# A change to a kernel

A Trainium2 kernel in Tile. Each change is traced through the code before it is run; then its result is given, and at the end why.

## The reference

~~~python
import math
import jax, jax.numpy as jnp
from jax import lax
import numpy as np
D_MODEL = 1024
BATCH = 1
SEQ = 512
DEPTH = 2
HEAD_DIM = 64
A_GROUPS = ((128, 1), (512, 4), (2048, 16))
A_HEADS_PER_GROUP = 4
A_HEADS = A_HEADS_PER_GROUP * len(A_GROUPS)
A_WIDTH = A_HEADS * HEAD_DIM
B_HEADS = D_MODEL // HEAD_DIM
B_WIDTH = B_HEADS * HEAD_DIM
N_A = DEPTH // 2
N_B = DEPTH - N_A
D_FF = 2816
CONV_W = 3
ROPE_DIM = HEAD_DIM // 4
ROPE_THETA = 500000.0
BLK = 128
EPS = 1e-6
NEG = -1e30
kernel_name = "yoco_dilated_fox_convffn_trunk"
def rms_norm(x, g):
    x32 = x.astype(jnp.float32)
    y = x32 * lax.rsqrt(jnp.mean(x32 * x32, axis=-1, keepdims=True) + EPS)
    return (y * g.astype(jnp.float32)).astype(x.dtype)
def rope_tables(T):
    pos = jnp.arange(T, dtype=jnp.float32)
    inv = ROPE_THETA ** (-jnp.arange(0, ROPE_DIM, 2, dtype=jnp.float32) / ROPE_DIM)
    ang = pos[:, None] * inv[None, :]
    return jnp.cos(ang), jnp.sin(ang)
def apply_rope(t, cos, sin):
    half = ROPE_DIM // 2
    c = cos[None, :, None, :].astype(t.dtype)
    s = sin[None, :, None, :].astype(t.dtype)
    x1 = t[..., :half]
    x2 = t[..., half:ROPE_DIM]
    return jnp.concatenate([x1 * c - x2 * s, x2 * c + x1 * s, t[..., ROPE_DIM:]], axis=-1)
def banded_attention(q, k, v, n_back):
    N, L, H, D = q.shape
    nb = L // BLK
    qb = q.reshape(N, nb, BLK, H, D)
    kb = k.reshape(N, nb, BLK, H, D)
    vb = v.reshape(N, nb, BLK, H, D)
    def with_prev(t):
        prev = jnp.pad(t[:, :-1], ((0, 0), (1, 0), (0, 0), (0, 0), (0, 0)))
        return jnp.concatenate([prev, t], axis=2)
    kc, vc = with_prev(kb), with_prev(vb)
    s = jnp.einsum('nbqhd,nbkhd->nbhqk', qb, kc).astype(jnp.float32) * (D ** -0.5)
    rel = (jnp.arange(BLK)[:, None] + BLK) - jnp.arange(2 * BLK)[None, :]
    band = (rel >= 0) & (rel <= n_back)
    has_prev = (jnp.arange(nb)[:, None, None] > 0) | (jnp.arange(2 * BLK)[None, None, :] >= BLK)
    mask = band[None] & has_prev
    s = jnp.where(mask[None, :, None], s, NEG)
    m = jnp.max(s, axis=-1, keepdims=True)
    p = jnp.exp(s - m)
    l = jnp.sum(p, axis=-1, keepdims=True)
    o = jnp.einsum('nbhqk,nbkhd->nbqhd', (p / l).astype(v.dtype), vc)
    lse = (m + jnp.log(l))[..., 0]
    return o.reshape(N, L, H, D), lse.transpose(0, 1, 3, 2).reshape(N, L, H)
def dilated_mixer(xn, w_qkv, w_o, cos, sin):
    B, T, _ = xn.shape
    qkv = xn @ w_qkv
    q, k, v = jnp.split(qkv, 3, axis=-1)
    q = apply_rope(q.reshape(B, T, A_HEADS, HEAD_DIM), cos, sin)
    k = apply_rope(k.reshape(B, T, A_HEADS, HEAD_DIM), cos, sin)
    v = v.reshape(B, T, A_HEADS, HEAD_DIM)
    G = A_HEADS_PER_GROUP
    outs, lses = [], []
    for g, (window, r) in enumerate(A_GROUPS):
        L = T // r
        Lp = -(-L // BLK) * BLK
        def gather(t):
            t = t[:, :, g * G:(g + 1) * G].reshape(B, L, r, G, HEAD_DIM)
            t = t.transpose(0, 2, 1, 3, 4).reshape(B * r, L, G, HEAD_DIM)
            return jnp.pad(t, ((0, 0), (0, Lp - L), (0, 0), (0, 0)))
        o, lse = banded_attention(gather(q), gather(k), gather(v), window // r)
        o = o[:, :L].reshape(B, r, L, G, HEAD_DIM).transpose(0, 2, 1, 3, 4).reshape(B, T, G, HEAD_DIM)
        lse = lse[:, :L].reshape(B, r, L, G).transpose(0, 2, 1, 3).reshape(B, T, G)
        outs.append(o)
        lses.append(lse)
    alpha = jax.nn.softmax(jnp.stack(lses, axis=0), axis=0)
    o = jnp.concatenate([outs[g] * alpha[g][..., None].astype(outs[g].dtype)
                         for g in range(len(A_GROUPS))], axis=2)
    return o.reshape(B, T, A_WIDTH) @ w_o
def fox_mixer(xn, w_q, w_o, k, v, c):
    B, T, _ = xn.shape
    q = (xn @ w_q).reshape(B, T, B_HEADS, HEAD_DIM)
    c_t = c.transpose(0, 2, 1)
    scale = HEAD_DIM ** -0.5
    outs = []
    for i in range(T // BLK):
        q0, q1 = i * BLK, (i + 1) * BLK
        s = jnp.einsum('bqhd,bkhd->bhqk', q[:, q0:q1], k[:, :q1]).astype(jnp.float32) * scale
        s = s + (c_t[:, :, q0:q1, None] - c_t[:, :, None, :q1])
        causal = jnp.arange(q0, q1)[:, None] >= jnp.arange(q1)[None, :]
        s = jnp.where(causal, s, NEG)
        p = jax.nn.softmax(s, axis=-1).astype(v.dtype)
        outs.append(jnp.einsum('bhqk,bkhd->bqhd', p, v[:, :q1]))
    o = jnp.concatenate(outs, axis=1)
    return o.reshape(B, T, B_WIDTH) @ w_o
def conv_ffn(xn, w_up, cw, cb, w_down):
    a = xn @ w_up
    T = a.shape[1]
    ap = jnp.pad(a, ((0, 0), (CONV_W - 1, 0), (0, 0)))
    a = sum(ap[:, j:j + T] * cw[j] for j in range(CONV_W)) + cb
    gate, val = jnp.split(a, 2, axis=-1)
    return (jax.nn.gelu(gate, approximate=True) * val) @ w_down
def setup_inputs(seed: int = 0) -> dict:
    key = jax.random.key(seed)
    ks = jax.random.split(key, 14)
    def nrm(k, shape, fan_in):
        return jax.random.normal(k, shape, jnp.float32) * fan_in ** -0.5
    return {
        "x": jax.random.normal(ks[0], (BATCH, SEQ, D_MODEL), jnp.float32),
        "norm_gains": 1.0 + 0.05 * jax.random.normal(ks[1], (DEPTH, 4, D_MODEL), jnp.float32),
        "w_qkv_a": nrm(ks[2], (N_A, D_MODEL, 3 * A_WIDTH), D_MODEL),
        "w_o_a": nrm(ks[3], (N_A, A_WIDTH, D_MODEL), A_WIDTH),
        "w_q_b": nrm(ks[4], (N_B, D_MODEL, B_WIDTH), D_MODEL),
        "w_o_b": nrm(ks[5], (N_B, B_WIDTH, D_MODEL), B_WIDTH),
        "kv_norm": 1.0 + 0.05 * jax.random.normal(ks[6], (D_MODEL,), jnp.float32),
        "w_kvf": nrm(ks[7], (D_MODEL, 2 * B_WIDTH + B_HEADS), D_MODEL),
        "b_f": 3.0 + 0.5 * jax.random.normal(ks[8], (B_HEADS,), jnp.float32),
        "w_up": nrm(ks[9], (DEPTH, D_MODEL, 2 * D_FF), D_MODEL),
        "conv_w": nrm(ks[10], (DEPTH, CONV_W, 2 * D_FF), CONV_W),
        "conv_b": 0.01 * jax.random.normal(ks[11], (DEPTH, 2 * D_FF), jnp.float32),
        "w_down": nrm(ks[12], (DEPTH, D_FF, D_MODEL), D_FF),
    }
def reference(x, norm_gains, w_qkv_a, w_o_a, w_q_b, w_o_b, kv_norm, w_kvf, b_f,
              w_up, conv_w, conv_b, w_down):
    B, T, _ = x.shape
    cos, sin = rope_tables(T)
    h = x
    k_sh = v_sh = c_sh = None
    for l in range(DEPTH):
        g = norm_gains[l]
        if l < N_A:
            mix = dilated_mixer(rms_norm(h, g[0]), w_qkv_a[l], w_o_a[l], cos, sin)
        else:
            if l == N_A:
                kvf = rms_norm(h, kv_norm) @ w_kvf
                k_sh = kvf[..., :B_WIDTH].reshape(B, T, B_HEADS, HEAD_DIM)
                v_sh = kvf[..., B_WIDTH:2 * B_WIDTH].reshape(B, T, B_HEADS, HEAD_DIM)
                log_f = jax.nn.log_sigmoid((kvf[..., 2 * B_WIDTH:] + b_f).astype(jnp.float32))
                c_sh = jnp.cumsum(log_f, axis=1)
            j = l - N_A
            mix = fox_mixer(rms_norm(h, g[0]), w_q_b[j], w_o_b[j], k_sh, v_sh, c_sh)
        h = h + rms_norm(mix, g[1])
        f = conv_ffn(rms_norm(h, g[2]), w_up[l], conv_w[l], conv_b[l], w_down[l])
        h = h + rms_norm(f, g[3])
    return h
_drawn_inputs = setup_inputs
def setup_inputs(seed=0):
    import zlib
    import numpy as np
    out = dict(_drawn_inputs(seed))
    spreads = {}
    factors = {'conv_b': 4.734}
    for name, (base, spread) in spreads.items():
        noise = np.random.default_rng([zlib.crc32(name.encode()), seed]).standard_normal(out[name].shape)
        drawn = base * np.exp(spread * noise) if base else spread * noise
        out[name] = __import__('jax').numpy.asarray(drawn.astype(out[name].dtype))
    for name, factor in factors.items():
        out[name] = (out[name] * factor).astype(out[name].dtype)
    return out
~~~

## The kernel

This version passes the check below. Parts that the changes do not touch are left out, as marked.

~~~python
from contextlib import ExitStack
from itertools import chain
import concourse.bass as bass
import concourse.tile as tile
from concourse import mybir
from concourse.masks import make_identity
from concourse._compat import with_exitstack
F32 = mybir.dt.float32
F32R = mybir.dt.float32r
BF16 = mybir.dt.bfloat16
AF = mybir.ActivationFunctionType
ALU = mybir.AluOpType
D = 1024
T = 512
NB = 4
# ... lines 16 to 23 left out
ND = NF // 2
LAST = 3
class Weights:
    def __init__(self, nc, new_raw, new_pair, pieces):
# ... lines 28 to 31 left out
        self.n_dma = self.n_split = self.n_get = 0
    def load(self, n):
        while self.n_dma < min(n, len(self.pieces)):
            raw = self.new_raw(self.n_dma)
            for dst, src in self.pieces[self.n_dma](raw):
                self.nc.sync.dma_start(dst, src)
            self.raw[self.n_dma] = raw
            self.n_dma += 1
    def high(self, minus=False, copy=None):
        if self.n_split < len(self.pieces):
            self.load(self.n_split + 1 + self.ahead_dma)
            raw, pair = self.raw.pop(self.n_split), self.new_pair()
            if self.n_split in self.keep:
                self.keep[self.n_split] = raw
            scales = self.scales.get(self.n_split)
            if scales is None:
                (copy or self.nc.scalar.copy)(pair[:, 0], raw)
            else:
                for i, g in enumerate(scales):
                    s = slice(i * 1024 // len(scales), (i + 1) * 1024 // len(scales))
                    self.nc.scalar.activation(pair[:, 0, s], raw[:, s], AF.Identity, scale=g)
            self.half_done.append((raw, pair))
            if minus:
                self.minus()
# ... lines 56 to 58 left out
    def low(self):
        if self.half_done:
            raw, pair = self.half_done.pop()
            scales = self.scales.get(self.n_split)
            if scales is None:
                self.nc.vector.tensor_tensor(pair[:, 1], raw, pair[:, 0].bitcast(F32), ALU.subtract)
            else:
                for i, g in enumerate(scales):
                    s = slice(i * 1024 // len(scales), (i + 1) * 1024 // len(scales))
                    self.nc.vector.scalar_tensor_tensor(pair[:, 1, s], raw[:, s], g, pair[:, 0, s].bitcast(F32),
                                                        ALU.mult, ALU.subtract)
            self.ready[self.n_split] = (pair[:, 0], pair[:, 1])
            self.n_split += 1
    def take(self, k):
        self.load(self.n_split + k + self.ahead_dma)
        raws = [self.raw.pop(self.n_split + i) for i in range(k)]
        self.n_split += k
        return raws
    def low_added(self):
        if self.half_done:
            raw, pair = self.half_done.pop()
            self.nc.gpsimd.dma_start(pair[:, 1], raw, accum_op=ALU.add)
            self.ready[self.n_split] = (pair[:, 0], pair[:, 1])
            self.n_split += 1
    def high_added(self):
        self.high(True)
        self.low_added()
    def split(self, n):
        while self.n_split < min(n, len(self.pieces)):
            self.high()
            self.low()
    def get(self):
        self.n_get += 1
        self.split(self.n_get + self.ahead - 1)
        return self.ready.pop(self.n_get - 1)
@with_exitstack
def trunk_kernel(ctx, tc, x, norm_gains, w_qkv_a, w_o_a, w_q_b, w_o_b, kv_norm, w_kvf, b_f,
                 w_up, conv_w, conv_b, w_down, rope, out):
    nc = tc.nc
    act, dve, pool, pe, sp = nc.scalar, nc.vector, nc.gpsimd, nc.tensor, nc.sync
# ... lines 99 to 119 left out
    def add(f):
        pieces.append(f)
    for g in range(3):
        for s in range(4):
            def f(raw, g=g, s=s):
                v = raw.rearrange("p (k t c) -> p k t c", k=2, t=2)
                src = wqkv.rearrange("(k p) (t c) -> p k t c", p=128, c=256)
                return [(v[:, k], src[:, 2 * s + k, g:g + 4:3, :]) for k in range(2)]
# ... lines 128 to 139 left out
    dT = [tc.dram_tile([ND, 128, 2048], F32, name=f"dT{l}") for l in range(2)]
    def add_ffn(l):
# ... lines 142 to 149 left out
        for j in range(ND):
            add(lambda raw, j=j: [(raw[:, 0:512], w_down[l][j * 256:j * 256 + 128, 0:512]),
                                  (raw[:, 512:1024], dT[l][j, :, 0:512])])
            add(lambda raw, j=j: [(raw, dT[l][j, :, 512:1536])])
        add_rows(w_down[l], range(1, NF, 2))
# ... lines 155 to 171 left out
    def new_raw(n):
        if n >= 6:
            return t4([128, 1024], name="wraw")
        if n % 2 == 0:
            early.append(t8([128, 2, 1024], name="wearly"))
        return early[-1][:, n % 2]
    W = Weights(nc, new_raw, lambda: t8([128, 2, 1024], F32R, name="w"), pieces)
    W.keep.update({first_values + i: None for i in range(4)})
    ctx.enter_context(tc.manual_schedule())
    h = cst.tile([128, NB, D], F32, name="h")
    def load_x(i, *blocks):
        s = slice(i * 512, (i + 1) * 512)
        for b in blocks:
            sp.dma_start(h[:, b, s], xv[b * 128:(b + 1) * 128, s])
    def load_gain(src, name):
        t = t4([128, D], name=name)
        sp.dma_start(t, bass.AP(tensor=src.tensor, offset=src.offset, ap=[[0, 128], [1, D]]))
# ... lines 189 to 235 left out
    sp.dma_start(rp, rope)
# ... lines 237 to 241 left out
    def rstd_h(b, between=None):
# ... lines 243 to 247 left out
        if between is not None:
# ... lines 249 to 272 left out
    class Mix:
        def __init__(self, gain):
            self.gain, self.st = gain, {}
        def half(self, b, n, hf, o):
            self.part(b, n, o, H2[hf], n == 1)
# ... lines 278 to 290 left out
        def add(self, b, parts=(slice(0, D),), done=None):
# ... lines 292 to 294 left out
            for s in parts:
                dve.scalar_tensor_tensor(h[:, b, s], m[:, s], r, h[:, b, s], ALU.mult, ALU.add)
                if done is not None:
# ... lines 298 to 302 left out
    def transpose_in(b, xn, xT, between=None):
        pts = []
        for i in range(2):
# ... lines 306 to 308 left out
            pts.append(pt)
        s = slice(b * 128, b * 128 + 128)
        for i, pt in enumerate(pts):
            if i and between is not None:
# ... lines 313 to 315 left out
            dve.tensor_tensor(lo[:, :, s], pt, hi[:, :, s].bitcast(F32), ALU.subtract)
# ... lines 317 to 324 left out
    class Proj:
# ... lines 326 to 332 left out
        def step(self, kc, b, hf):
# ... lines 334 to 336 left out
            if kc == 0:
                self.banks[b, hf] = bank([128, 512], name="acc")
            mm3(self.banks[b, hf], ah[:, s], al[:, s], w[0][:, H2[hf]], w[1][:, H2[hf]], kc == 0, kc == self.KC - 1)
        def both(self, kc, b):
            if (kc, b) not in self.done:
                self.done.add((kc, b))
                for hf in range(2):
                    self.step(kc, b, hf)
        def finish(self, bd, ahead, hook=None, after={}):
            n = self.KC - self.R
            if hook is None:
                for kc in range(n):
                    for b in range(NB):
                        self.both(kc, b)
                    self.w[kc] = None
            else:
                self.weight(n - 1)
                for b in range(NB):
# ... lines 355 to 358 left out
            for b in range(NB):
                for hf in range(2):
                    for i in range(self.R):
                        if b == 0 and hf == 0:
                            W.ahead = ahead + self.R - i
                        self.step(n + i, b, hf)
                    bd.half(b, hf, hf, self.banks[b, hf])
                    if (b, hf) in after:
                        after[b, hf]()
            W.ahead = 4
    class Boundary:
# ... lines 370 to 375 left out
        def half(self, i, n, hf, o):
            b = self.order[i]
            self.mix.half(b, n, hf, o)
# ... lines 379 to 390 left out
        def transpose(self, b):
            if self.xT is None:
                self.xT = new_xT(self.name)
            transpose_in(b, self.xn.pop(b), self.xT)
    class SharedBoundary(Boundary):
# ... lines 396 to 399 left out
        def half(self, i, n, hf, o):
            b = self.order[i]
            self.mix.half(b, n, hf, o)
# ... lines 403 to 414 left out
        def transpose(self, b, later=None):
            if self.xT is None:
                self.xT = new_xT(self.name)
                self.X = [t8([128, 4, T], name=f"xf{i}") for i in range(2)]
                self.nD = tc.dram_tile([NB, 2, 128, T], F32, name="nD")
# ... lines 420 to 422 left out
            for i in range(2):
# ... lines 424 to 428 left out
                pts.append(pt)
                xfs.append(xf)
            for i, xf in enumerate(xfs):
                hi, lo = self.xT[0][i][:, :, s], self.xT[1][i][:, :, s]
                act.copy(hi, xf)
                dve.tensor_tensor(lo, xf, hi.bitcast(F32), ALU.subtract)
            if later is not None:
# ... lines 436 to 443 left out
        def sum(self, name):
            o, a, b = self.parts(name)
            dve.tensor_tensor(o, a, b, ALU.subtract)
# ... lines 447 to 454 left out
        def sum_low(self, name, added):
# ... lines 456 to 459 left out
            else:
                dve.tensor_tensor(lo, o, hi.bitcast(F32), ALU.subtract)
        def load_second(self, kc):
            if kc < KD:
                self.n[kc] = n = t2([128, NB, 128], name="nt")
                s = slice((kc % 4) * 128, (kc % 4) * 128 + 128)
                sp.dma_start(n, self.nD[:, kc // 4, :, s].rearrange("b p t -> p b t"))
        def second(self, xT, kc):
# ... lines 468 to 471 left out
            dve.scalar_tensor_tensor(lo, n, g, hi.bitcast(F32), ALU.mult, ALU.subtract)
    class Final:
# ... lines 474 to 477 left out
        def out(self, b, parts=H2):
            self.mix.add(b, parts, lambda s: sp.dma_start(outv[b * 128:(b + 1) * 128, s], h[:, b, s]))
        def half(self, i, n, hf, o):
            self.mix.half(self.order[i], n, hf, o)
# ... lines 482 to 489 left out
    def first_products(bd, n):
        bd.norm(3)
        outs = [bank([128, T], name="first") for _ in range(n)]
        ws = []
        for i, o in enumerate(outs):
            if i == 1:
                W.ahead -= 1
            ws.append(W.get())
            feat_mm(ws[i], bd.xT, o, LO)
            if i < 2:
                bd.transpose(2 + i)
            if i == 1:
                W.ahead = 2
        for w, o in zip(ws, outs):
            feat_mm(w, bd.xT, o, HI)
        return outs
    def load_conv(l):
        rows = t2([44, 4, 128], name="cv_rows")
        for j in range(3):
            sp.dma_start(rows[:, j, :], conv_w[l, j].rearrange("(c p) -> c p", p=128))
        sp.dma_start(rows[:, 3, :], conv_b[l].rearrange("(c p) -> c p", p=128))
        return rows
    def conv_columns(rows):
        pc = bank([128, 4, 44], name="cv_ps")
        for j in range(4):
            pe.transpose(pc[:, j, :], rows[:, j, :], ident[:44, :44])
        cp = sml.tile([128, 4, 44], F32, tag="conv", name="conv", bufs=1)
        dve.tensor_copy(cp, pc)
        return cp
    def down_sums(pairs, place, queue, lag, behind, steps=False):
        live, n = [], len(pairs)
        def store(i):
            l, j = pairs[i]
            for q, t in enumerate(live[i]):
                queue.dma_start(dT[l][j, :, q * 1024:q * 1024 + 1024], t)
        for i in range(n + lag + behind):
            if i < n:
                l, j = pairs[i]
                a, b = place()
                live.append((a, b))
                r = w_down[l][j * 256:j * 256 + 256, :].rearrange("(c p) d -> c p d", p=128)
                sp.dma_start(a, r[0])
                sp.dma_start(b[:, 0:512], r[1, :, 512:1024])
                sp.dma_start(b[:, 512:1024], r[1, :, 0:512])
            single = steps and i - lag == n - 1
            if single:
                store(i - lag - behind)
            if 0 <= i - lag < n:
                a, b = live[i - lag]
                a0, a1, b0, b1 = a[:, 0:512], a[:, 512:1024], b[:, 0:512], b[:, 512:1024]
                for o, p, m in ((a0, a1, a0), (a1, b0, a1), (b0, b0, a0), (b1, b1, b0)):
                    dve.tensor_tensor(o, p, m, ALU.subtract)
                    if single and o is not b1:
                        yield
# ... lines 544 to 549 stand in the diff
    def in_two():
        return [t4([128, 1024], name="dsums") for _ in range(2)]
    def ffn(l, bd, cp, nxt, ahead):
        hD = tc.dram_tile([NF, 128, T], F32, name="hD")
        sD = tc.dram_tile([ND, 128, 256], F32, name="sD")
        hc = {}
        def biased(c, banks):
            bb = t4([128, 2, T], name="bb")
            for s, ch in ((0, c), (1, NF + c)):
                act.activation(bb[:, s, :], banks[s], AF.Identity, bias=cp[:, 3, ch:ch + 1],
                               scale=cp[:, 2, ch:ch + 1])
            return bb
        def shifted(c, banks, bb, s):
            ps, ch = banks[s], s * NF + c
            for n in (1, 2):
                dve.scalar_tensor_tensor(bb[:, s, n:], ps[:, :T - n], cp[:, 2 - n, ch:ch + 1], bb[:, s, n:],
                                         ALU.mult, ALU.add)
        def taps(c, banks, between=None):
            bb = t4([128, 2, T], name="bb")
            for s, ch in ((0, c), (1, NF + c)):
                act.activation(bb[:, s, :], banks[s], AF.Identity, bias=cp[:, 3, ch:ch + 1],
                               scale=cp[:, 2, ch:ch + 1])
                shifted(c, banks, bb, s)
                if s == 0 and between is not None:
                    between()
            return bb
        gated = []
        def product():
            if gated:
                c, bb = gated.pop()
                if c - 1 in hc:
# ... lines 581 to 583 left out
        def glu(c, bb):
            act.activation(bb[:, 0, :], bb[:, 0, :], AF.Gelu_apprx_tanh)
            gated.append((c, bb))
# ... lines 587 to 591 left out
        def sums_in():
# ... lines 593 to 595 left out
            yield
            dve.tensor_tensor(v[0][:, :, LO], v[0][:, :, HI], v[0][:, :, LO], ALU.subtract)
            dve.tensor_tensor(v[0][:, :, HI], v[1][:, :, HI], v[0][:, :, HI], ALU.subtract)
            yield
            dve.tensor_tensor(v[1][:, :, HI], v[1][:, :, HI], v[0][:, :, LO], ALU.subtract)
            dve.tensor_tensor(v[1][:, :, LO], v[1][:, :, LO], v[1][:, :, HI], ALU.subtract)
            yield
            for X, src in ((XA, v[0]), (XB, v[1])):
                X += [t8([128, 4, T], F32R, name="xsh"), t8([128, 4, T], F32R, name="xsl")]
                for k in (0, 2):
                    s = slice(k, k + 2)
                    act.copy(X[0][:, s], src[:, s])
                    act.activation(X[1][:, s], src[:, s], AF.Copy, scale=-1.0)
                    pool.dma_start(X[1][:, s], src[:, s], accum_op=ALU.add)
                    yield
        W2 = {}
        def grab(more):
            W.load(W.n_split + 1)
            raw = W.raw.pop(W.n_split)
            W.n_split += 1
            W.load(W.n_split + more)
            return raw
        def prepare(p):
            first = p == PAIRS[0]
            def high(a, raw):
                w[a] = t8([128, 2, 1024], F32R, name="w")
                act.copy(w[a][:, 0], raw)
                W2[p, a] = w[a].rearrange("p s (k c) -> p s k c", k=4)
            def low(a, raw, engine=dve):
                engine.tensor_tensor(w[a][:, 1], raw, w[a][:, 0].bitcast(F32), ALU.subtract)
# ... lines 626 to 630 left out
            high("A11", ga)
            if first:
                added("A11", ga)
            yield
            if not first:
                low("A11", ga)
            yield
            va = grab(1)
            s3 = t4([128, 1024], name="wsum")
            dve.tensor_tensor(s3, ga, va, ALU.subtract)
            high("S3", s3)
            yield
            vb = grab(1)
            dve.tensor_tensor(va, va, vb, ALU.add)
            yield
            s2 = t4([128, 1024], name="wsum") if first else ga
            dve.tensor_tensor(s2, va, ga, ALU.subtract)
            high("S2", s2)
            gb = grab(1)
            high("A12", gb)
            yield
            low("S2", s2)
            low("A12", gb, dve if first else pool)
            high("S1", va)
            added("S1", va)
            W.load(W.n_split + 2)
            yield
            low("S3", s3)
            pool.tensor_tensor(gb, gb, s2, ALU.subtract)
            high("A22", vb)
            added("A22", vb)
            W.load(W.n_split + 3)
            yield
            high("S4", gb)
            added("S4", gb)
            yield
        def prepare_last():
            for added in (False, True, False, False):
                W.high(added)
                (W.low_added if added else W.low)()
                yield
            pair_sums(0)
            yield
            pair_highs(0)
            pair_sums(1)
            yield
            pair_lows(0)
            yield
# ... lines 679 to 681 left out
        def pair_load(j):
            if j < ND:
                acts[j] = k = t8([128, 1024], name="dact")
                sp.dma_start(k[:, 0:512], hD[2 * j])
                sp.dma_start(k[:, s2_], hD[2 * j + 1, :, 256:512])
        def pair_sums(j):
            pair_load(j + 1)
            k = acts[j]
            dve.tensor_tensor(k[:, s3_], k[:, a11], k[:, s1_], ALU.subtract)
            dve.tensor_tensor(k[:, s1_], k[:, s1_], k[:, s2_], ALU.add)
            dve.tensor_tensor(k[:, s2_], k[:, s1_], k[:, a11], ALU.subtract)
# ... lines 693 to 698 left out
        def pair_lows(j):
            for w, r in zip(one[j], raws.pop(j)):
                dve.tensor_tensor(w[:, 1], r, w[:, 0].bitcast(F32), ALU.subtract)
        def load_two(j):
            if j < ND:
                later2[j] = k, r4 = t4([128, 768], name="dact2"), t2([128, 512], name="dt4")
                sp.dma_start(k[:, 0:256], sD[j])
                sp.dma_start(k[:, 256:768], hD[2 * j + 1])
                sp.dma_start(r4, dT[l][j, :, 1536:2048])
        def pair_two(j):
# ... lines 709 to 716 left out
            dve.tensor_tensor(k[:, 0:256], k[:, 256:512], k[:, 0:256], ALU.subtract)
            act.copy(ac[:, 1536:2048], r4)
            act.copy(ac[:, 0:768], k)
            dve.tensor_tensor(w[:, 1], r1, w[:, 0].bitcast(F32), ALU.subtract)
            dve.tensor_tensor(t4l, r4, ac[:, 1536:2048].bitcast(F32), ALU.subtract)
            dve.tensor_tensor(ac[:, 768:1536], k, ac[:, 0:768].bitcast(F32), ALU.subtract)
# ... lines 723 to 756 left out
        def down(nxt, ahead):
# ... lines 758 to 779 left out
            one.clear()
# ... lines 781 to 795 left out
            for i, b in enumerate(nxt.order):
                if ahead and i < 3:
                    W.split(W.n_split + 1)
                if b >= 2:
# ... lines 800 to 805 left out
                    if ahead and i == 1:
                        W.split(W.n_split + 1)
                    continue
                narrow = nxt.narrow and i == NB - 1
# ... lines 810 to 833 left out
        first = first_products(bd, 3)
        xT = bd.xT
        first.append(bank([128, T], name="first"))
        up(W.get(), first[3], range(KD))
        extra = sums_in()
        next(extra)
# ... lines 840 to 842 left out
        next(extra)
        W.high_added()
        post(1, first[2:4])
        W.ahead = 1
        steps = prepare(PAIRS[0])
        before = None
        for c in (2, 3):
            banks = [bank([128, T], name="up") for _ in range(2)]
            for s in range(2):
                up(W.get(), banks[s], range(KD))
                if s == 0 and before:
                    product()
                    bb = taps(*before)
                    next(steps)
                    glu(before[0], bb)
                else:
                    next(steps)
                for _ in range(3):
                    next(extra, None)
                if (c, s) != (3, 1):
                    next(steps)
# ... lines 864 to 880 left out
        def ends(pend):
            for c, banks, q, s1, s12 in pend:
                if s1 is not None:
# ... lines 884 to 889 left out
        for p in PAIRS:
# ... lines 891 to 895 left out
            def sums(dst, os, src):
                for q in range(2):
                    dve.tensor_tensor(dst[q] if isinstance(dst, list) else dst[:, q], os[q], src[:, q], ALU.add)
# ... lines 899 to 901 left out
            if p != PAIRS[0]:
                next(ready)
            next(steps)
            bbs = [biased(*pend[0][:2])]
            if p + 1 in PAIRS:
                next(steps)
# ... lines 908 to 911 left out
            next(steps)
# ... lines 913 to 915 left out
            next(steps)
            if p == PAIRS[0]:
                next(ready)
# ... lines 919 to 922 left out
            next(steps)
# ... lines 924 to 927 left out
            next(steps)
# ... lines 929 to 937 left out
            next(steps, None)
# ... lines 939 to 959 left out
        before = NF - 2, banks
# ... lines 961 to 971 left out
        W.ahead = 4
# ... lines 973 to 992 left out
    def reorder(copy, *blocks, parts=(0, 1)):
        for i in parts:
            for b in blocks:
                for part in range(2):
                    src = by_fourth(xT[part][i][:, :, b * 128:b * 128 + 128])
                    dst = xP[part][i].rearrange("p k (r l) -> p k r l", r=4)[:, :, :, b * 32:b * 32 + 32]
                    copy(dst, src.bitcast(F32))
# ... lines 1000 to 1034 left out
    def scores(g, *blocks):
        q, todo = qkT[g], []
        n = 256 if g == 0 else 128
        for b in blocks:
# ... lines 1039 to 1050 left out
            for hh in range(2):
# ... lines 1052 to 1054 left out
                for pr in range(2):
                    if g == 0:
                        todo.append((g, b, 2 * pr + hh, o[hh][:, pr, k0 * 128:], mask0[:, k0 * 128:],
                                     p[:, pr, k0 * 128:]))
                    else:
                        todo.append((g, b, 2 * pr + hh, o[hh][:, pr, :], mask0[:, 128:256] if g == 1 else mask2,
                                     p[:, 2 * hh + pr, :]))
        for n, a in enumerate(todo):
            later_exps.append(softmax(*a))
# ... lines 1064 to 1081 left out
    def stat_out():
        sp.dma_start(sd.rearrange("(b p) c -> p b c", p=128), st0)
    def stat_in():
        sp.dma_start(st[:, 0], sd.rearrange("(l r) c -> l r c", r=4))
    fac = []
    def factors():
# ... lines 1088 to 1093 left out
        dve.tensor_tensor(f, mn[:, None].to_broadcast([128, 3, 4, 4]), m, ALU.subtract)
        act.activation(f, f, AF.Exp)
        for _ in range(2):
            next(down0)
# ... lines 1098 to 1102 left out
        for g in (1, 2):
# ... lines 1104 to 1107 left out
            if g == 1:
                fac.append(t4([128, 4, 4, HD], name="fac"))
                dve.tensor_copy(fac[0], f[:, 0, :, :, None].to_broadcast([128, 4, 4, HD]))
        fac.append(t4([128, 2, T], name="ow"))
# ... lines 1112 to 1136 left out
    def combine(g, pr):
# ... lines 1138 to 1145 left out
        dve.tensor_tensor(lo, t, hi.bitcast(F32), ALU.subtract)
    def v_proj0(between):
        banks = []
        ws = [[t.rearrange("p (k c) -> p k c", k=4) for t in W.get()] for _ in range(2)]
        for b in range(4):
            if b % 2 == 0:
                banks.append(bank([128, 2, 256], name="v_ps"))
# ... lines 1153 to 1166 left out
    L = later
    W.ahead = 1
# ... lines 1169 to 1176 left out
    def low0(b, i, pt, k0=0):
        ks, s = slice(k0, k0 + pt.shape[1]), slice(b * 128, b * 128 + 128)
        dve.tensor_tensor(xT[1][i][:, ks, s], pt, xT[0][i][:, ks, s].bitcast(F32), ALU.subtract)
# ... lines 1180 to 1190 left out
    def first_low(k):
        s, g = slice(512 * k, 512 * k + 512), columns(k)[0]
        dve.scalar_tensor_tensor(w0[:, 1, s], raw0[:, s], g, w0[:, 0, s].bitcast(F32), ALU.mult, ALU.subtract)
# ... lines 1194 to 1207 left out
    W.ready[0] = (w0[:, 0], w0[:, 1])
    W.n_split = 1
# ... lines 1210 to 1227 left out
    W.high()
    W.low()
# ... lines 1230 to 1233 left out
    W.split(3)
# ... lines 1235 to 1239 left out
    W.split(4)
# ... lines 1241 to 1250 left out
    W.split(5)
# ... lines 1252 to 1258 left out
    W.split(6)
# ... lines 1260 to 1263 left out
    W.ahead = 4
    qk_post(0, 3, qk_banks[3])
    reorder(pool.tensor_copy, 2, 3, parts=(1,))
    W.split(9)
    factors_in()
    reorder(act.copy, 2, 3, parts=(0,))
    sums = down_sums([(1, 6), (1, 7)], in_two, sp, 1, 3)
    next(sums)
    def wide_proj(g, name, post, between, sums=range(4)):
        banks = [bank([128, T], name=name) for _ in range(4)]
        for s in range(4):
# ... lines 1275 to 1285 left out
            if s in sums:
                next(down0)
# ... lines 1288 to 1293 left out
    down0 = down_sums([*[(0, j) for j in range(ND)], (1, 8)], in_one, sp, 1, 1, True)
    v_proj0([[L(qk_transpose, 0, 0), L(qk_transpose, 0, 1), L(next, down0)],
             [L(qk_transpose, 0, 2), L(qk_transpose, 0, 3), L(scores, 0, 0, 1), L(next, sums), L(next, down0)]])
    wide_proj(1, "qk_ps", qk_post, [
        [],
        [L(scores, 0, 2, 3), L(next, sums)],
        [L(next, sums)],
        [stat_out, L(next, sums)]])
    wide_proj(2, "qk_ps", qk_post, [
        [L(next, sums)],
        [L(f, g, b) for f, g in ((p_transpose, 0), (qk_transpose, 1)) for b in range(4)],
        [L(scores, 1, 0, 1, 2, 3)],
        [exps, stat_in]])
    W.ahead = 3
    wide_proj(1, "v_ps", v_post, [
        [L(qk_transpose, 2, 0), L(qk_transpose, 2, 1)],
        [L(qk_transpose, 2, 2), L(qk_transpose, 2, 3), L(scores, 2, 0, 1)],
        [L(next, down0), L(next, down0), L(scores, 2, 2, 3), factors],
        []], (0, 1, 3))
    pv(0, 0)
    for b in range(4):
        p_transpose(1, b)
    pv(0, 1)
    weigh(0)
    weigh(1)
    for b in range(4):
        p_transpose(2, b)
    combine(0, 0)
    pv(1, 0)
    pv(1, 1)
    combine(0, 1)
    combine(1, 0)
    pv(2, 0)
    pv(2, 1)
    combine(1, 1)
    combine(2, 0)
    combine(2, 1)
    rows = load_conv(0)
    grow = t2([16, 128], name="g_rows")
    sp.dma_start(grow[0:8, :], kv_norm.rearrange("(k p) -> k p", p=128))
    sp.dma_start(grow[8:16, :], norm_gains[1, 0].rearrange("(k p) -> k p", p=128))
    gcol = sml.tile([128, 16], F32, tag="gcol", name="gcol", bufs=1)
    cp = []
    def late():
        cp.append(conv_columns(rows))
        pg = bank([128, 16], name="g_ps")
# ... lines 1340 to 1350 stand in the diff
    dve.memset(wfp[:, :, 16:32].bitcast(F32), 0.0)
    dve.tensor_copy(wfp[:, :, 0:16], wf)
    dve.tensor_tensor(wfp[:, :, 32:48], wf, wfp[:, :, 0:16].bitcast(F32), ALU.subtract)
    bfc = sml.tile([16, 1], F32, tag="bfc", name="bfc", bufs=1)
    sp.dma_start(bfc, b_f.rearrange("(p o) -> p o", o=1))
    bd2 = SharedBoundary(load_gain(norm_gains[0, 3], "gain03"), gcol, "xk")
    ffn(0, bd, cp[0], bd2, 4)
    kst = {}
    def keep_keys(c, o):
        if c % 2 == 0:
            kst[c // 2] = t8([128, 2, 2, T], F32R, name=f"kst{c // 2}")
        k = kst[c // 2][:, c % 2]
        act.copy(k[:, 0], o)
        dve.tensor_tensor(k[:, 1], o, k[:, 0].bitcast(F32), ALU.subtract)
    def keys(c):
        o = bank([128, T], name="k_ps")
        feat_mm(W.get(), bd2.xT, o, ALL)
        keep_keys(c, o)
    c8 = t2([16, T], name="c8")
    def gates():
        fo = bank([48, T], name="f_ps")
        for kc in range(KD):
            for part in range(2):
                pe.matmul(fo, wfp[:, kc, :], xs(bd2.xT, kc, ALL)[part], start=kc + part == 0,
                          stop=kc + part == KD)
        z = t2([16, T], name="z")
        act.activation(z, fo[0:16], AF.Identity, bias=bfc)
        dve.tensor_tensor(z, fo[32:48], z, ALU.add)
        yield
        u = t2([16, T], name="u")
# ... lines 1381 to 1384 left out
        yield
        dve.tensor_scalar(u, e, 1.0, None, ALU.add)
        dve.scalar_tensor_tensor(e, u, -1.0, e, ALU.add, ALU.subtract)
# ... lines 1388 to 1391 left out
        yield
        dve.tensor_tensor(e, e, u, ALU.mult)
        dve.tensor_tensor(lg, lg, e, ALU.subtract)
        dve.tensor_tensor(z, z, lg, ALU.subtract)
        dve.memset(u, 1.0)
        yield
        dve.tensor_tensor_scan(c8, u, z, 0.0, ALU.mult, ALU.add)
        dve.tensor_scalar(c8, c8, 8.0, None, ALU.mult)
        yield
    class Split:
        def __init__(self, raws):
            self.raws, self.w = list(raws), [t8([128, 2, 1024], F32R, name="w") for _ in raws]
            for w, raw in zip(self.w, raws):
                act.copy(w[:, 0], raw)
        def low(self, p, added=False):
            w, raw = self.w[p], self.raws[p]
            if added:
                act.activation(w[:, 1], raw, AF.Copy, scale=-1.0)
                pool.dma_start(w[:, 1], raw, accum_op=ALU.add)
            else:
                dve.tensor_tensor(w[:, 1], raw, w[:, 0].bitcast(F32), ALU.subtract)
            self.raws[p] = None
# ... lines 1414 to 1423 left out
    def right_values(r):
# ... lines 1425 to 1429 left out
        for p in range(2):
            sp.dma_start(two_rows(ts[p]), value_rows(r, 1, p))
        return ts
    bia = {}
    def load_bias(n):
        j, i = divmod(n, 4)
        if j < 8:
# ... lines 1437 to 1439 left out
            sp.dma_start(t[:, :, :m], bass.AP(tensor=s.tensor, offset=s.offset, ap=[[0, 128], [T, 2], [1, m]]))
# ... lines 1441 to 1456 left out
    def q_low(j):
        if j >= 8:
            return
        o, t = qps.pop(j)[0], qT[j]
        dve.tensor_tensor(t[:, 1], o, t[:, 0].bitcast(F32), ALU.subtract)
    cd = tc.dram_tile([4, 16, T], F32, name="cd")
    xTq = [], []
    def query_input(*kcs):
        for kc in kcs:
            if kc % 4 == 0:
                for part, name in zip(xTq, ("xqh", "xql")):
                    part.append(t8([128, 4, T], F32R, name=f"{name}{kc // 4}"))
            bd2.second(xTq, kc)
    first, second = bd2.order[:2], bd2.order[2:]
    gate = gates()
    W.ahead, W.ahead_dma = 1, 1
    wv = [[W.get() for _ in range(2)] for _ in range(2)]
    left = [[W.keep.pop(first_values + 2 * r + p) for p in range(2)] for r in range(2)]
    raw = [(bd2.xT[0][i], bd2.xT[1][i]) for i in range(2)]
    v1, v11 = two_banks("v_ps"), two_banks("v_ps")
    s1 = [t2([128, 512], name="s1") for _ in range(2)]
    def one_block(o, i, part):
        s = slice(256 + i * 128, 384 + i * 128)
        for p in range(2):
            wh, wl = [two_rows(t) for t in wv[part][p]]
            for k in range(2):
                kc = 2 * p + k
                mm3(o, raw[part][0][:, kc, s], raw[part][1][:, kc, s], wh[:, k], wl[:, k], kc == 0, kc == 3)
    one_block(v1[0], 0, 0)
    right = [None, right_values(1)]
# ... lines 1487 to 1495 stand in the diff
    wv = None
    W.high()
    kw, kb = [W.get() for _ in range(2)], two_banks("k_ps")
    feat_mm(kw[0], bd2.xT, kb[0], HI)
    bd2.transpose(second[1])
    feat_mm(kw[1], bd2.xT, kb[1], HI)
    bd2.sum("T1")
    bd2.sum_high("T1")
    for p in range(2):
        dve.tensor_tensor(right[1][p], right[0][p], right[1][p], ALU.add)
    W.low()
    wb = Split(right[1])
    feat_mm(kw[0], bd2.xT, kb[0], LO)
    keep_keys(0, kb[0])
    for p in range(2):
        wb.low(p)
    bd2.sum_low("T1", False)
    feat_mm(kw[1], bd2.xT, kb[1], LO)
    keep_keys(1, kb[1])
    kw = kb = None
    W.high_added()
    for p in range(2):
        dve.tensor_tensor(right[0][p], left[0][p], right[0][p], ALU.add)
        dve.tensor_tensor(left[0][p], left[0][p], right[1][p], ALU.add)
    bd2.sum("X3")
    bd2.sum("T2")
    keys(2)
    bd2.sum_high("T2")
    wa = Split(left[0])
    wa.low(1, True)
    wa.low(0)
    bd2.sum_low("T2", False)
    next(gate)
    v4 = two_banks("v_ps")
    values(v4, bd2.S[0], 256, wb)
    wb = None
    for p in range(2):
        dve.tensor_tensor(left[1][p], left[1][p], left[0][p], ALU.add)
    left[0] = None
    right[1] = None
    W.high_added()
    bd2.sum("T4")
    next(gate)
    keys(3)
    next(gate)
# ... lines 1541 to 1554 stand in the diff
        dve.tensor_tensor(r[i], v2[i], s1[i], ALU.subtract)
    W.high_added()
    keys(4)
    next(gate)
    bd2.sum_high("X3")
    bd2.sum_low("X3", True)
    wd = Split(right[0])
    wd.low(0)
    v3 = two_banks("v_ps")
    values(v3, raw[1], 0, wc)
    wc = None
    last = [t4([128, 1024], name="vraw") for _ in range(2)]
    for p in range(2):
        sp.dma_start(two_rows(last[p]), value_rows(1, 1, p))
    bd2.load_second(0)
    wd.low(1)
    right = None
    for i in range(2):
        dve.tensor_tensor(r[i], r[i], v4[i], ALU.add)
    W.high_added()
    next(gate)
    keys(5)
    for i in range(2):
        dve.tensor_tensor(Vt[0][:, i], v3[i], r[i], ALU.subtract)
    v3 = r = None
    bd2.sum_high("T4")
    bd2.sum_low("T4", False)
    we = Split(last)
    last = None
    for p in range(2):
        we.low(p)
    Vt.append(t8([128, 4, 512], name="Vt1"))
# ... lines 1587 to 1589 left out
    for i in range(2):
        dve.tensor_tensor(r[i], v2[i], s1[i], ALU.subtract)
# ... lines 1592 to 1594 left out
    for i in range(4):
        rel = t2([16, T], name="rel")
        dve.tensor_scalar(rel, c8, -1.0, c8[:, i * 128:i * 128 + 1], ALU.mult, ALU.add)
        sp.dma_start(cd[i], rel)
# ... lines 1599 to 1608 left out
    W.split(W.n_split + 1)
# ... lines 1610 to 1612 left out
    W.ahead = 2
# ... lines 1614 to 1672 left out
    def f_pv(j, i):
        if i == 0:
            ops[j] = bank([128, T], name="o_ps")
        o = ops[j]
        for k in range(i + 1):
            for hh in range(2):
                hd = 2 * j + hh
                pe.matmul(o[64 * hh:64 * hh + 64, i * 128:(i + 1) * 128],
                          Vt[hd // 8][:, k, (hd % 8) * 64:(hd % 8) * 64 + 64], pT[j, i, hh][:, k, :],
                          start=k == 0, stop=k == i)
        del pT[j, i, 0], pT[j, i, 1]
    def f_out_high(j):
        o = ops[j]
        if j % 2 == 0:
            OTb[j // 2] = t8([128, 2, 2, T], F32R, name=f"OTb{j // 2}")
        t = OTb[j // 2]
        act.copy(t[:, 0, j % 2, :], o)
    def f_out_low(j):
        o, t = ops.pop(j), OTb[j // 2]
        dve.tensor_tensor(t[:, 1, j % 2, :], o, t[:, 0, j % 2, :].bitcast(F32), ALU.subtract)
    units = [(j, i) for j in range(8) for i in range(4)]
    po = Proj(8, 4, lambda kc: (OTb[kc // 2][:, 0, kc % 2, :], OTb[kc // 2][:, 1, kc % 2, :]))
    wo = W.n_get + 7
    fill = [(kc, b) for b in range(2) for kc in range(4)]
    W.ahead, W.ahead_dma = 1, 1
    for i in range(3):
        q_part(1, i)
        if i == 0:
            W.split(W.n_get + 1)
    f_mask(0, 0)
# ... lines 1703 to 1709 stand in the diff
        while pv_next < n - 2:
            j, i = units[pv_next]
            pv_next += 1
            f_pv(j, i)
            if i == 3:
                outs.append(j)
    f_scores(0, (0, 1))
    W.ahead_dma = 0
    for n in range(N + 3):
        live = n < N
        if live:
            j, i = units[n]
            load_bias(n + 3)
            if i == 2:
                q_part(j + 2, 1)
                f_scores(j, (2, 3))
                if j + 1 < 8:
                    f_scores(j + 1, (0, 1))
                values_of(n)
        if live:
            f_exp(j, i)
        if 1 <= n <= N:
            f_norm(*units[n - 1])
        if live:
            if n + 1 < N:
                f_mask(*units[n + 1])
            if i == 1:
                q_low(j + 1)
            if i == 2 and j < 2 or (j, i) in ((6, 2), (7, 1)):
                W.low()
            if i == 3 and j:
                f_out_low(j - 1)
            if i != 2:
# ... lines 1743 to 1750 stand in the diff
            W.minus()
            W.low_added()
            if j == 5:
                W.high(copy=dve.tensor_copy)
                W.low()
        if n >= N + 3 - len(fill):
            po.both(*fill[n - N - 3 + len(fill)])
        if n >= N and n % 4 in (0, 2):
            values_of(n)
        while outs:
            f_out_high(outs.pop())
        if live and i == 0:
            q_high(j + 1)
        if live and (i == (j < 2) if j < 6 else (j, i) in ((6, 1), (7, 0))):
            W.high()
        if live and (j, i) in ((0, 1), (1, 1), (2, 1), (3, 1), (4, 1), (4, 3), (5, 2), (6, 1), (7, 0)):
            W.load(W.n_dma + 1)
    for _ in range(3):
        next(down1)
    f_out_low(7)
    W.ahead, W.ahead_dma = 4, 2
    cp = conv_columns(load_conv(1))
    bd = Boundary(load_gain(norm_gains[1, 1], "gain11"), load_gain(norm_gains[1, 2], "gain12"), "xc")
    po.finish(bd, 4)
    ffn(1, bd, cp, Final(load_gain(norm_gains[1, 3], "gain13")), 0)
_INS = ["x", "norm_gains", "w_qkv_a", "w_o_a", "w_q_b", "w_o_b", "kv_norm", "w_kvf", "b_f",
        "w_up", "conv_w", "conv_b", "w_down"]
_OUTS = [((1, 512, 1024), "float32")]
def _rope_table():
    import numpy as np
# ... lines 1781 to 1787 left out
def kernel(**inputs):
# ... lines 1789 to 1796 left out
    for name, a in vals:
        arrays[f"in_{name}_dram"] = a
        args.append(nc.dram_tensor(f"in_{name}_dram", a.shape, _mybir.dt.from_np(a.dtype), kind="ExternalInput").ap())
    for i, (shape, dtype) in enumerate(_OUTS):
        dt = _mybir.dt.from_np(_np.dtype(dtype))
        args.append(nc.dram_tensor(f"out_{i}_dram", shape, dt, kind="ExternalOutput").ap())
# ... lines 1803 to 1806 left out
~~~

## The check

Each version is built for the chip and then run in the instruction-level simulator with its race detector on. The run must end, and the outputs must be finite and agree with the reference within bounds. A version can fail by a data race, a semaphore race, a deadlock, NaN or inf, wrong values, a read of memory that it has not written, or a refusal by the build. The simulator fills memory that was never written with NaN and refuses most reads of bytes that still belong to an earlier tile. Tile gives a tile its slot at its first write; tiles of one tag take their slots in the order in which the code first writes them, while other ready work may be reordered; a deadlock over slots is found when the kernel is built.

## Change 1, to the kernel above

~~~diff
--- before.py
+++ after.py
@@ -544,6 +544,31 @@
             if i >= lag + behind and not single:
                 store(i - lag - behind)
             yield
+    def down_each(pairs):
+        stores = []
+        def store():
+            for dst, src in stores:
+                sp.dma_start(dst, src)
+            stores.clear()
+        for l, j in pairs:
+            store()
+            a, b = in_one()
+            r = w_down[l][j * 256:j * 256 + 256, :].rearrange("(c p) d -> c p d", p=128)
+            sp.dma_start(a, r[0])
+            sp.dma_start(b[:, 0:512], r[1, :, 512:1024])
+            sp.dma_start(b[:, 512:1024], r[1, :, 0:512])
+            yield
+            a0, a1, b0, b1 = a[:, 0:512], a[:, 512:1024], b[:, 0:512], b[:, 512:1024]
+            for o, p, m in ((a0, a1, a0), (a1, b0, a1), (b0, b0, a0), (b1, b1, b0)):
+                store()
+                dve.tensor_tensor(o, p, m, ALU.subtract)
+                if o is a1:
+                    stores.append((dT[l][j, :, 0:1024], a))
+                if o is b1:
+                    stores.append((dT[l][j, :, 1024:2048], b))
+                yield
+        store()
+        yield
     def in_one():
         t = t8([128, 2, 1024], name="dsums")
         return t[:, 0], t[:, 1]
@@ -1340,11 +1365,13 @@
         pe.transpose(pg, grow, ident[:16, :16])
         dve.tensor_copy(gcol, pg)
     bd = Boundary(load_gain(norm_gains[0, 1], "gain01"), load_gain(norm_gains[0, 2], "gain02"), "xb")
-    down2 = down_sums([(1, 0), (1, 1)], in_one, pool, 1, 0)
-    more = L(next, down2)
-    next(down2)
+    down2 = down_each([(1, 0), (1, 1)])
+    more = L(next, down2, None)
+    more()
     Proj(6, 4, lambda kc: (OT[kc // 2][:, 0, kc % 2, :], OT[kc // 2][:, 1, kc % 2, :])).finish(
-        bd, 4, late, {(0, 0): more, (1, 0): more})
+        bd, 4, late, {(b, hf): more for b in range(NB) for hf in range(2)})
+    more()
+    more()
     wf = t2([128, 8, 16], name="wf")
     sp.dma_start(wf, w_kvf[:, 2048:2064].rearrange("(k p) c -> p k c", p=128))
     wfp = sml.tile([128, 8, 48], F32R, tag="wfp", name="wfp", bufs=1)
@@ -1487,9 +1514,10 @@
     act.copy(s1[0], v1[0])
     W.split(W.n_split + 1)
     one_block(v11[0], 0, 1)
-    W.split(W.n_split + 1)
+    W.high()
     one_block(v1[1], 1, 0)
     bd2.transpose(second[0], lambda: bd2.norm(second[1]))
+    W.low()
     act.copy(s1[1], v1[1])
     right[0] = right_values(0)
     one_block(v11[1], 1, 1)
@@ -1541,14 +1569,14 @@
     v2 = two_banks("v_ps")
     values(v2, bd2.S[0], 0, wa)
     wa = None
+    wc = Split(left[1])
+    left = None
+    wc.low(1, True)
+    wc.low(0)
     Vt = [t8([128, 4, 512], name="Vt0")]
     for i in range(2):
         dve.tensor_tensor(Vt[0][:, 2 + i], v11[i], s1[i], ALU.add)
     v11 = None
-    wc = Split(left[1])
-    left = None
-    wc.low(1, True)
-    wc.low(0)
     bd2.S.pop(0)
     r = [t2([128, 512], name="vr") for _ in range(2)]
     for i in range(2):
@@ -1703,7 +1731,7 @@
     N = len(units)
     pv_next = 0
     down1 = down_sums([(1, 9), (1, 10), (1, 5)], in_one, pool, 2, 0)
-    down2 = down_sums([(1, 2), (1, 3), (1, 4)], in_one, pool, 1, 0)
+    down2 = down_each([(1, 2), (1, 3), (1, 4)])
     outs = []
     def values_of(n):
         nonlocal pv_next
@@ -1743,8 +1771,8 @@
                 q_part(j + 1 + (i > 0), (i + 3) % 4)
             if (j, i) in ((7, 1), (7, 2)):
                 next(down1)
-            if i == 0 and 1 <= j <= 4:
-                next(down2)
+            if 1 <= j <= 5:
+                next(down2, None)
         if 2 <= n < N + 2:
             f_transpose(*units[n - 2])
         if live and i == 1 and 2 <= j < 6:
~~~

### Trace

**Step 1. Hunks in order.**
- H1 adds the generator `down_each`. It uses one `in_one()` tile (t8, 8 KiB per partition) per pair, three loads on `sp`, four in-place dve subtractions, and stores to `dT[l][j]` on `sp`.
- H2 changes the first `down2` to `down_each([(1,0),(1,1)])`, called once before `finish`, after all eight halves, and twice after.
- H3 changes one `W.split` to `W.high()`, with `W.low()` placed after `bd2.transpose(second[0], ...)`.
- H4 moves `wc = Split(left[1])` and its lows ahead of `Vt[0]`.
- H5 changes the second `down2` to `down_each` over (1,2), (1,3), (1,4).
- H6 steps it at every unit with `1 <= j <= 5`.

**Step 2. Arithmetic of H1.** The four operations are a0=a1−a0, a1=b0−a1, b0=b0−a0, b1=b1−b0. They have the same operands and order as in `down_sums`. Could a store take a half that is not final? `a` is queued after the second operation, and operations three and four write only b0 and b1. `b` is queued after the fourth. Since a0, a1, b0, b1 are bound once per pair, `o is a1` and `o is b1` each hit exactly once. Destinations `0:1024` and `1024:2048` match the old `q * 1024` slices. Each dve output coincides exactly with one input, with no shifted overlap. Two fp32 SBUF inputs are legal on VectorE, and both start at partition 0.

**Step 3. Trips of H2.** One pair yields 1+4=5 times, two pairs yield 10, and the final `store(); yield` makes 11.
- Call 1, before `finish`: loads of (1,0).
- Calls 2 to 5 at (0,0), (0,1), (1,0), (1,1): its four operations. Call 4 stores `a` before the third operation.
- Call 6 at (2,0): `store()` writes `b`, then the second tile is placed and loaded.
- Calls 7 to 9 at (2,1), (3,0), (3,1): operations one to three.
- Call 10, first trailing `more()`: operation four. Call 11: the last store.

Total calls are 1+8+2=11, so both tables are stored in full before `ffn(0, ...)`. The default None would absorb any excess call.

**Step 4. Trips of H6.** Three pairs give 15+1=16 yields. The call line stands at the level of `if (j, i) in ((7, 1), (7, 2))`, under `if live`, so it runs for every i: 5×4=20 calls. The 16th falls at (4,3) and the remaining four return None. Are `dT[1][2..4]` complete before ffn 1 loads them? `down1` writes (1,5), (1,9) and (1,10) even later, with `for _ in range(3): next(down1)` after the loop, and ffn 1 comes after `po.finish`. The printed `W.load` calls in this loop advance one piece at a time, while the dT pieces of layer 1 lie beyond its up weights.

**Step 5. Move of the stores to `sp`.** A store waiting on dve holds later loads on that queue. Could that close a cycle? Each store follows its subtraction in the code by one call, and that subtraction needs only loads issued earlier. The wait points backwards. Tile orders store after dve and the later dT read after the store by semaphore, so DMA queue order is not relied on.

**Step 6. t8 slots in H2.** Previously two dsums tiles were live around (0,0) and none after (1,0). Now one is live throughout `finish`, including when `bd.transpose` brings the four xT tiles. Does it fit? The t8 count is left out. A comparison comes from the unchanged second `po.finish(bd, 4)`: KC=8 leaves two OTb tiles for its tail (kc 4 to 7), four resident weights plus four ahead, and four xT tiles, 14. The first has KC=6, hence two OT tiles in its tail (kc 2 to 5), with the same eight weights, the same four xT tiles, and one dsums tile: 15. Pair 0's last read is issued before pair 1 is placed, so the two need not overlap in code order. The comparison assumes that no other tile is live in the unseen lines, and it leaves the first one tile above the second.

**Step 7. t8 slots in H6.** The new residence is (4,0) to (4,3). Previously the third tile was finished at (4,0), just before that unit's `W.high()` took a t8. Is the dsums slot missed there? At (4,0) kst[0] and kst[1] are past their last scores (head pair 3 at (3,2)), so kst holds two. OTb[0] and OTb[1] make two, plus one dsums: five. In the passing version at (3,0), kst holds three, OTb one, and dsums (the third tile) one: also five, followed by the same `W.high()`. Vt and xTq are the same at both units. One weight is produced at j=3 and one at j=4, each replacing one q weight. OTb[2] arrives only with `f_out_high(4)` at (5,2), after the dsums tile is dead.

**Step 8. H3.** `W.split(n_split + 1)` is `high(); low()` for one piece. Now `half_done` holds one entry across `one_block`, `transpose` and `norm`. The printed parts between contain no `W.get`, `W.high` or `W.low`, and `n_split` is unchanged, so `scales.get(self.n_split)` in `low` names the same piece. The next `W.high()` comes after `wv = None`, with `half_done` empty again. The two `kw` gets find both pieces ready. The raw t4 lives longer: at `norm(second[1])` there are four left, two xn and two raws, about eight. The later, unchanged `W.high()` after `right_values(0)` has four left, two right, one xn and two raws, about nine. Scratch inside `norm` is left out, so this is a comparison rather than a total.

**Step 9. H4.** `wc` needs two t8 and `Vt[0]` one, in either order. Reads of `wa` by `values(v2, ...)` precede both. `left[1]` was formed earlier by `tensor_tensor(left[1][p], left[1][p], left[0][p], ALU.add)`, so `Split` reads final values, and `left = None` still follows construction. `v11` and `s1` stay untouched until the Vt additions. `wc.low(1, True)` negates on act and then accumulates by a GpSimd DMA, which the Trainium skill on DMA names as the queue for accumulation. The negation is an earlier write of the same tile, so Tile orders it first.

**Step 10. Weighing.** No printed line gives a wrong operand, an unstored table or an unordered access. The riskiest new access is the t8 first write while a dsums tile is still resident, in `finish` and at (4,0). At (4,0) it is closed by the equal demand of unit (3,0); in `finish` one more tile is live than in `po.finish(bd, 4)`, which leaves a doubt. A slot deadlock remains the residual risk through unseen pool sizes; a pass is forecast.

Verdict before the run: it passes the check (chance of passing: 85 in 100).

### Result

The version passed the check.

## Why change 1 passed

A near version produced NaN or inf:

~~~text
NonfiniteError: dT1_76 has 65536 nan elements, 50%
~~~

From that version to this one:

~~~diff
--- before.py
+++ after.py
@@ -546,5 +546,11 @@
             yield
     def down_each(pairs):
+        stores = []
+        def store():
+            for dst, src in stores:
+                sp.dma_start(dst, src)
+            stores.clear()
         for l, j in pairs:
+            store()
             a, b = in_one()
             r = w_down[l][j * 256:j * 256 + 256, :].rearrange("(c p) d -> c p d", p=128)
@@ -555,10 +561,13 @@
             a0, a1, b0, b1 = a[:, 0:512], a[:, 512:1024], b[:, 0:512], b[:, 512:1024]
             for o, p, m in ((a0, a1, a0), (a1, b0, a1), (b0, b0, a0), (b1, b1, b0)):
+                store()
                 dve.tensor_tensor(o, p, m, ALU.subtract)
                 if o is a1:
-                    pool.dma_start(dT[l][j, :, 0:1024], a)
+                    stores.append((dT[l][j, :, 0:1024], a))
                 if o is b1:
-                    pool.dma_start(dT[l][j, :, 1024:2048], b)
+                    stores.append((dT[l][j, :, 1024:2048], b))
                 yield
+        store()
+        yield
     def in_one():
         t = t8([128, 2, 1024], name="dsums")
@@ -1362,4 +1371,6 @@
     Proj(6, 4, lambda kc: (OT[kc // 2][:, 0, kc % 2, :], OT[kc // 2][:, 1, kc % 2, :])).finish(
         bd, 4, late, {(b, hf): more for b in range(NB) for hf in range(2)})
+    more()
+    more()
     wf = t2([128, 8, 16], name="wf")
     sp.dma_start(wf, w_kvf[:, 2048:2064].rearrange("(k p) c -> p k c", p=128))
@@ -1504,7 +1515,8 @@
     W.split(W.n_split + 1)
     one_block(v11[0], 0, 1)
-    W.split(W.n_split + 1)
+    W.high()
     one_block(v1[1], 1, 0)
     bd2.transpose(second[0], lambda: bd2.norm(second[1]))
+    W.low()
     act.copy(s1[1], v1[1])
     right[0] = right_values(0)
@@ -1558,12 +1570,12 @@
     values(v2, bd2.S[0], 0, wa)
     wa = None
+    wc = Split(left[1])
+    left = None
+    wc.low(1, True)
+    wc.low(0)
     Vt = [t8([128, 4, 512], name="Vt0")]
     for i in range(2):
         dve.tensor_tensor(Vt[0][:, 2 + i], v11[i], s1[i], ALU.add)
     v11 = None
-    wc = Split(left[1])
-    left = None
-    wc.low(1, True)
-    wc.low(0)
     bd2.S.pop(0)
     r = [t2([128, 512], name="vr") for _ in range(2)]
@@ -1760,5 +1772,5 @@
             if (j, i) in ((7, 1), (7, 2)):
                 next(down1)
-            if 1 <= j <= 4:
+            if 1 <= j <= 5:
                 next(down2, None)
         if 2 <= n < N + 2:
~~~

The place easiest to break is the number of times the first `down2` is advanced. `down_each([(1, 0), (1, 1)])` yields 5 times per pair and once more after its closing `store()`, so both tables are complete only at call 11. There is one `more()` before `finish` and eight hooks inside it, which makes 9 calls. The two added `more()` lines make 11: call 10 runs the fourth subtraction of (1, 1), and call 11 stores `b` to `dT[1][1, :, 1024:2048]`.

The near version lacked those two calls. It stored without deferral, so 10 calls would have sufficed, but it made 9. It stopped after the third subtraction of (1, 1), and that half was never stored.

The piece `[(raw, dT[l][j, :, 512:1536])]` reads 128 × 1024 = 131072 elements. Columns 1024 to 1535 are 128 × 512 = 65536 of them, exactly 50%, as the message says for `dT1_76`. The reading instruction is not named; this load is the likely one.

The rule comes from the code, since a generator runs only as far as it is called, together with the check's NaN fill of unwritten memory. Because stores are now deferred, one extra call without the other would still leave the last store out (not run).

On a chip. No chip run of this version is shown, and a pass in the simulator leaves that open.

The trace in hindsight. The forecast was right. Step 3 decided it: recounted, 5 + 5 + 1 = 11 yields against 1 + 8 + 2 = 11 calls, with call 10 doing the fourth operation and call 11 the last store. Step 2 supplies the destinations, whose slices agree with the code. Step 6 and step 7 rested on left-out lines, namely the t8 pool size, where `OT` is placed and where `kst` is last read, and step 4 on a left-out piece order. The pass settles that this build finds a slot assignment and that the simulated run meets no unwritten dT; it does not confirm the tile counts themselves. Step 10 put slot pressure first as the risk, while the near failure lay in the call count that step 3 had closed.

To carry over. When a generator that emits instructions is cut into more yields or its stores are deferred by a call, recount its yields against every call site, and check that the last store is reached before the table is read.
